# Issue order around the norms: deferred value evacuation, ordering edges on weight splits and Strassen sums, transposed broadcast, and a single-slice pair norm

A Trainium2 kernel in Tile, reviewed for correctness before it was run.

## The reference

~~~python
import jax
import jax.numpy as jnp
from jax import lax
import numpy as np
D_MODEL = 1024
BATCH = 1
SEQ = 512
DEPTH = 2
N_A_LAYERS = DEPTH // 2
N_B_LAYERS = DEPTH - N_A_LAYERS
HEAD_DIM = 64
MIX_WIDTH = D_MODEL
MEM_HEADS = 4
MEM_WIDTH = MEM_HEADS * HEAD_DIM
MAIN_WIDTH = MIX_WIDTH - MEM_WIDTH
CHUNK = 128
A_GROUPS = 6
A_GROUP_DIM = MAIN_WIDTH // A_GROUPS
FOX_HEADS = MAIN_WIDTH // HEAD_DIM
Q_BLOCK = 128
N_MEM = 256
D_FF = -(-8 * D_MODEL // (3 * 256)) * 256
RMS_EPS = 1e-6
LN_EPS = 1e-5
FORGET_BIAS = 4.0
kernel_name = "yoco_gmlp_fox_memory_hybrid"
def rmsnorm(x, g):
    xf = x.astype(jnp.float32)
    y = xf * lax.rsqrt(jnp.mean(xf * xf, axis=-1, keepdims=True) + RMS_EPS)
    return (y * g.astype(jnp.float32)).astype(x.dtype)
def layernorm(x, g, b):
    xf = x.astype(jnp.float32)
    mu = jnp.mean(xf, axis=-1, keepdims=True)
    xc = xf - mu
    y = xc * lax.rsqrt(jnp.mean(xc * xc, axis=-1, keepdims=True) + LN_EPS)
    return (y * g.astype(jnp.float32) + b.astype(jnp.float32)).astype(x.dtype)
def memory_attention(q_mem, mem_n, w_mem_kv):
    B, S, _ = q_mem.shape
    M = mem_n.shape[1]
    k, v = jnp.split(mem_n @ w_mem_kv, 2, axis=-1)
    q = q_mem.reshape(B, S, MEM_HEADS, HEAD_DIM)
    k = k.reshape(B, M, MEM_HEADS, HEAD_DIM)
    v = v.reshape(B, M, MEM_HEADS, HEAD_DIM)
    logits = jnp.einsum('bshd,bmhd->bhsm', q, k).astype(jnp.float32) * (HEAD_DIM ** -0.5)
    p = jax.nn.softmax(logits, axis=-1).astype(v.dtype)
    o = jnp.einsum('bhsm,bmhd->bshd', p, v)
    return o.reshape(B, S, MEM_WIDTH)
def chunked_spatial_gating(u, v, w_s, b_s, ln_g, ln_b):
    B, S, _ = u.shape
    u = jax.nn.gelu(u)
    v = layernorm(jax.nn.gelu(v), ln_g, ln_b)
    nc = S // CHUNK
    vc = v.reshape(B, nc, CHUNK, A_GROUPS, A_GROUP_DIM)
    mask = jnp.tril(jnp.ones((CHUNK, CHUNK), dtype=bool))
    w = jnp.where(mask[None], w_s, jnp.zeros((), w_s.dtype))
    s = jnp.einsum('gts,bcsgd->bctgd', w, vc) + b_s.T[None, None, :, :, None]
    return u * s.reshape(B, S, MAIN_WIDTH)
def forgetting_attention(q, k, v, log_f):
    B, S, H, Dh = q.shape
    c = jnp.cumsum(log_f, axis=1)
    cT = c.transpose(0, 2, 1)
    nb = S // Q_BLOCK
    qb = q.reshape(B, nb, Q_BLOCK, H, Dh).transpose(1, 0, 2, 3, 4)
    cb = cT.reshape(B, H, nb, Q_BLOCK).transpose(2, 0, 1, 3)
    kpos = jnp.arange(S)
    scale = Dh ** -0.5
    def block(args):
        i, qi, ci = args
        qpos = i * Q_BLOCK + jnp.arange(Q_BLOCK)
        logits = jnp.einsum('bthd,bshd->bhts', qi, k).astype(jnp.float32) * scale
        logits = logits + ci[..., :, None] - cT[..., None, :]
        mask = kpos[None, :] <= qpos[:, None]
        logits = jnp.where(mask, logits, -jnp.inf)
        p = jax.nn.softmax(logits, axis=-1).astype(v.dtype)
        return jnp.einsum('bhts,bshd->bthd', p, v)
    o = lax.map(block, (jnp.arange(nb), qb, cb))
    return o.transpose(1, 0, 2, 3, 4).reshape(B, S, H * Dh)
def setup_inputs(seed: int = 0) -> dict:
    key = jax.random.key(seed)
    ks = jax.random.split(key, 24)
    f32 = jnp.float32
    def dense(k, shape, fan_in):
        return jax.random.normal(k, shape, f32) * (fan_in ** -0.5)
    def gain(k, shape):
        return 1.0 + 0.05 * jax.random.normal(k, shape, f32)
    x = jax.random.normal(ks[0], (BATCH, SEQ, D_MODEL), f32)
    mem = jax.random.normal(ks[1], (BATCH, N_MEM, D_MODEL), f32)
    w_shared_kv = jnp.concatenate([
        dense(ks[19], (D_MODEL, 2 * MAIN_WIDTH), D_MODEL),
        0.1 * dense(ks[20], (D_MODEL, FOX_HEADS), D_MODEL)], axis=-1)
    return {
        'x': x,
        'mem': mem,
        'ln_mix_pre': gain(ks[2], (DEPTH, D_MODEL)),
        'ln_mix_post': gain(ks[3], (DEPTH, D_MODEL)),
        'ln_ffn_pre': gain(ks[4], (DEPTH, D_MODEL)),
        'ln_ffn_post': gain(ks[5], (DEPTH, D_MODEL)),
        'ln_mem': gain(ks[6], (DEPTH, D_MODEL)),
        'w_mem_kv': dense(ks[7], (DEPTH, D_MODEL, 2 * MEM_WIDTH), D_MODEL),
        'w_out': dense(ks[8], (DEPTH, MIX_WIDTH, D_MODEL), MIX_WIDTH),
        'w_ffn_gate': dense(ks[9], (DEPTH, D_MODEL, D_FF), D_MODEL),
        'w_ffn_up': dense(ks[10], (DEPTH, D_MODEL, D_FF), D_MODEL),
        'w_ffn_down': dense(ks[11], (DEPTH, D_FF, D_MODEL), D_FF),
        'w_in_a': dense(ks[12], (N_A_LAYERS, D_MODEL, 2 * MAIN_WIDTH + MEM_WIDTH), D_MODEL),
        'w_spatial': dense(ks[13], (N_A_LAYERS, A_GROUPS, CHUNK, CHUNK), CHUNK),
        'b_spatial': 1.0 + 0.05 * jax.random.normal(ks[14], (N_A_LAYERS, A_GROUPS, CHUNK), f32),
        'ln_v_g': gain(ks[15], (N_A_LAYERS, MAIN_WIDTH)),
        'ln_v_b': 0.02 * jax.random.normal(ks[16], (N_A_LAYERS, MAIN_WIDTH), f32),
        'ln_shared': gain(ks[17], (D_MODEL,)),
        'w_shared_kv': w_shared_kv,
        'b_forget': FORGET_BIAS + 0.1 * jax.random.normal(ks[18], (FOX_HEADS,), f32),
        'w_in_b': dense(ks[21], (N_B_LAYERS, D_MODEL, MAIN_WIDTH + MEM_WIDTH), D_MODEL),
    }
def reference(x, mem, ln_mix_pre, ln_mix_post, ln_ffn_pre, ln_ffn_post, ln_mem,
              w_mem_kv, w_out, w_ffn_gate, w_ffn_up, w_ffn_down, w_in_a,
              w_spatial, b_spatial, ln_v_g, ln_v_b, ln_shared, w_shared_kv,
              b_forget, w_in_b):
    B, S, _ = x.shape
    h = x
    k_s = v_s = log_f_s = None
    for layer in range(DEPTH):
        a = rmsnorm(h, ln_mix_pre[layer])
        mem_n = rmsnorm(mem, ln_mem[layer])
        if layer < N_A_LAYERS:
            proj = a @ w_in_a[layer]
            u = proj[..., :MAIN_WIDTH]
            v = proj[..., MAIN_WIDTH:2 * MAIN_WIDTH]
            q_mem = proj[..., 2 * MAIN_WIDTH:]
            main = chunked_spatial_gating(u, v, w_spatial[layer], b_spatial[layer],
                                          ln_v_g[layer], ln_v_b[layer])
        else:
            if layer == N_A_LAYERS:
                s_in = rmsnorm(h, ln_shared)
                kvf = s_in @ w_shared_kv
                k_s = kvf[..., :MAIN_WIDTH].reshape(B, S, FOX_HEADS, HEAD_DIM)
                v_s = kvf[..., MAIN_WIDTH:2 * MAIN_WIDTH].reshape(B, S, FOX_HEADS, HEAD_DIM)
                log_f_s = jax.nn.log_sigmoid(kvf[..., 2 * MAIN_WIDTH:].astype(jnp.float32)
                                             + b_forget.astype(jnp.float32))
            proj = a @ w_in_b[layer - N_A_LAYERS]
            q = proj[..., :MAIN_WIDTH].reshape(B, S, FOX_HEADS, HEAD_DIM)
            q_mem = proj[..., MAIN_WIDTH:]
            main = forgetting_attention(q, k_s, v_s, log_f_s)
        mixed = jnp.concatenate([main, memory_attention(q_mem, mem_n, w_mem_kv[layer])], axis=-1)
        h = h + rmsnorm(mixed @ w_out[layer], ln_mix_post[layer])
        f = rmsnorm(h, ln_ffn_pre[layer])
        f = (jax.nn.silu(f @ w_ffn_gate[layer]) * (f @ w_ffn_up[layer])) @ w_ffn_down[layer]
        h = h + rmsnorm(f, ln_ffn_post[layer])
    return h
_drawn_inputs = setup_inputs
def setup_inputs(seed=0):
    import zlib
    import numpy as np
    out = dict(_drawn_inputs(seed))
    spreads = {}
    factors = {'ln_mem': 5.18,
     'ln_v_b': 5.969,
     'b_forget': 28.472,
     'b_spatial': 2.788,
     'ln_v_g': 4.021,
     'ln_shared': 8.0}
    for name, (base, spread) in spreads.items():
        noise = np.random.default_rng([zlib.crc32(name.encode()), seed]).standard_normal(out[name].shape)
        drawn = base * np.exp(spread * noise) if base else spread * noise
        out[name] = jnp.asarray(drawn.astype(out[name].dtype))
    for name, factor in factors.items():
        out[name] = (out[name] * factor).astype(out[name].dtype)
    return out
~~~

## The kernel before

This version passed the check below.

Parts that the change does not touch are left out, as marked.

~~~python
from contextlib import ExitStack
import concourse.bass as bass
import concourse.tile as tile
from concourse import mybir
from concourse._compat import with_exitstack
F32 = mybir.dt.float32
F32R = mybir.dt.float32r
BF16 = mybir.dt.bfloat16
AF = mybir.ActivationFunctionType
ALU = mybir.AluOpType
AX = mybir.AxisListType
PSUM = bass.MemoryType.PSUM
P = 128
T = 512
D = 1024
KT = 8
TB = T // P
NMEM = 256
MAIN = 768
NG = 6
HID = 22
HEADS = 12
MH = 4
RMS_EPS = 1e-6
LN_EPS = 1e-5
NEG = -1.0e30
G_MIX_PRE, G_MIX_POST, G_FFN_PRE, G_FFN_POST, G_MEM, G_SHARED = 0, 2, 4, 6, 8, 10
HALVES = ((0, 256), (256, 512))
FULL = (0, 512)
ORDER = (6, 7, 0, 1, 2, 3, 4, 5)
@with_exitstack
def hybrid(ctx: ExitStack, tc: tile.TileContext, i: dict, out: bass.AP):
    nc = tc.nc
    cp = ctx.enter_context(tc.tile_pool(name="const", bufs=1))
    ap = ctx.enter_context(tc.tile_pool(name="acts", bufs=36))
    yp = ctx.enter_context(tc.tile_pool(name="plain", bufs=12))
    tp = ctx.enter_context(tc.tile_pool(name="temps", bufs=4))
    wp = ctx.enter_context(tc.tile_pool(name="weights", bufs=4))
    sp = ctx.enter_context(tc.tile_pool(name="small", bufs=8))
    pp = ctx.enter_context(tc.tile_pool(name="psum", bufs=3, space=PSUM))
    n_of = {}
    last_load, last_exp = [None], [None]
    def name(s):
        n_of[s] = n_of.get(s, 0) + 1
        return f"{s}_{n_of[s]}"
    def act(s, dt=F32R, shape=(P, T)):
        return ap.tile(list(shape), dt, tag="a", name=name(s))
    def plain(s, shape=(P, T), dt=F32):
        return yp.tile(list(shape), dt, tag="y", name=name(s))
    def prob(s, shape=(P, T)):
        return tp.tile(list(shape), F32, tag="p", name=name(s), bufs=6)
    def temp(s, shape=(P, T), tag="t", bufs=4, dt=F32):
        return tp.tile(list(shape), dt, tag=tag, name=name(s), bufs=bufs)
    def small(s, n=4, dt=F32):
        return sp.tile([P, n], dt, tag=f"s{n}", name=name(s))
    def ps(tag, shape=(P, T), s="ps"):
        return pp.tile(list(shape), F32, tag=tag, name=name(s), bufs=2 if tag == "tr" else 3)
    V, A, PE, G = nc.vector, nc.scalar, nc.tensor, nc.gpsimd
    def zeros():
        t = plain("zeros", dt=BF16)
        V.memset(t, 0.0)
        return t
    def idle(n, t, behind=None):
        def run():
            o = ps("tr", s="idle")
            for _ in range(n):
                PE.matmul(o, t[:, :P], t, start=True, stop=True)
        if behind is None:
            return run()
        with tc.issue_after(behind.ins):
            run()
    zero = zeros()
    idle(10, zero)
    gains = cp.tile([P, 11 * 8 + 8], F32, name="gains")
    nc.scalar.dma_start(gains, i["gains"])
    def gain(block, k):
        c = block * KT + k
        return gains[:, c : c + 1]
    ident = cp.tile([P, P], F32, name="ident")
    tmp = temp("ones")
    V.memset(tmp, 1.0)
    G.affine_select(out=ident, in_=tmp[:, :P], pattern=[[1, P]], compare_op=ALU.is_equal,
                    fill=0.0, base=0, channel_multiplier=-1)
    tri = cp.tile([P, T], F32R, name="tri")
    G.affine_select(out=tri, in_=tmp, pattern=[[1, T]], compare_op=ALU.is_ge,
                    fill=0.0, base=0, channel_multiplier=-1)
    ident_b = cp.tile([P, P], BF16, name="ident_b")
    V.tensor_copy(ident_b, ident)
    neg_f = temp("neg_f")
    V.memset(neg_f, 0.0)
    G.affine_select(out=neg_f[:, :P], in_=neg_f[:, :P], pattern=[[-1, P]], compare_op=ALU.is_ge,
                    fill=NEG, base=0, channel_multiplier=1)
    neg = cp.tile([P, P], BF16, name="neg")
    V.tensor_copy(neg, neg_f[:, :P])
    avg = cp.tile([P, 1], F32, name="avg")
    V.memset(avg, 1.0 / D)
    mhalf = cp.tile([P, 4], F32, name="mhalf")
    V.memset(mhalf, -0.5)
    rms_eps = cp.tile([P, 1], F32, name="rms_eps")
    V.memset(rms_eps, RMS_EPS)
    early = cp.tile([P, 1], F32, name="early")
    A.activation(early, avg, AF.Copy, scale=2.0)
    def pair_of_parts(n=512, aside=False):
        if aside:
            return act("whi"), act("wlo")
        return (wp.tile([P, 512], F32R, tag="hi", name=name("whi"), bufs=8)[:, :n],
                wp.tile([P, 512], F32R, tag="lo", name=name("wlo"), bufs=8)[:, :n])
    def cut(pair, w):
        return [(pair[0][:, d : d + w], pair[1][:, d : d + w]) for d in range(0, pair[0].shape[1], w)]
    def loaded(src):
        raw = wp.tile([P, 1024], F32, tag="raw", name=name("raw"), bufs=4)
        last_load[0] = nc.sync.dma_start(raw, src)
        return raw
    def prepared(src, shape, eng=None):
        raw = wp.tile([P, 1024], F32, tag="raw", name=name("raw"), bufs=4)
# ... lines 116 to 118 left out
        return weight_parts(raw, shape, eng)
    def weight_parts(raw, shape, eng=None):
        n = shape[0] * shape[1]
        parts = []
# ... lines 123 to 127 left out
    def moving_pair(src, aside=False):
        raw = wp.tile([P, 1024], F32, tag="raw", name=name("raw"), bufs=4)
# ... lines 130 to 132 left out
        for x in range(2):
            hi, lo = (t.rearrange("p (m c) -> p m c", m=4) for t in pair_of_parts(aside=aside))
            split(four[:, :, x, :], hi, lo)
            parts.append((hi, lo))
        return parts
    def out_weights(layer, kp, dh, aside=False):
        return moving_pair(i["w_out"][layer, 4 * dh : 4 * dh + 4, :, 256 * kp : 256 * kp + 256]
                           .rearrange("m p c -> p m c"), aside)
    def down_weights(layer, k, dh, aside=False):
        return moving_pair(i["w_down"][layer, 4 * dh : 4 * dh + 4, :, k : k + 2, :]
                           .rearrange("m p k c -> p m (k c)"), aside)
    def token_products(o, x, w, tb, start, stop):
        c = slice(tb * P, (tb + 1) * P)
        return mm3(o.rearrange("p (m c) -> p m c", c=P), (x[0][:, c], x[1][:, c]), w, start, stop)
    def mm3(o, w, x, start, stop, more=False):
        PE.matmul(o, w[0], x[0], start=start, stop=False, skip_group_check=more)
        PE.matmul(o, w[0], x[1], start=False, stop=False, skip_group_check=more)
        return PE.matmul(o, w[1], x[0], start=False, stop=stop, skip_group_check=more)
    def group(ws, xs, cols, tags, nk=KT, what="ps", after={}, lag=0):
        c0, c1 = cols
        outs = [ps(t, (P, c1 - c0), s=what) for t in tags]
        def step(b, k):
            mm3(outs[b], ws[b][k], (xs[k][0][:, c0:c1], xs[k][1][:, c0:c1]), k == 0, k == nk - 1)
        last = len(ws) - 1
        for k in range(nk):
            for b in range(last):
                step(b, k)
            for x in range(0 if k == lag else k, k + 1) if k >= lag else ():
                step(last, x)
            if k in after:
                after[k]()
        return outs
    def queue(blocks):
        fs, loads = [], {}
        for load, some in blocks:
            loads.setdefault(max(len(fs) - 3, 0), []).append(load)
            fs += some
        def run(n):
            for f in (*loads.get(n, ()), fs[n]):
                f()
        return [lambda n=n: run(n) for n in range(len(fs))]
    def take(pieces, n):
        some = pieces[:n]
        del pieces[:n]
        return some
    def later(src_dst):
        with tc.issue_after(last_load[0].ins):
            for dst, src in src_dst:
                nc.sync.dma_start(dst, src)
    def split(src, hi, lo, eng=None):
        A.copy(hi, src)
        (eng or V).tensor_sub(lo, src, hi)
    def scaled_parts(src, g, hi, lo):
        A.activation(hi, src, AF.Copy, scale=g)
        V.scalar_tensor_tensor(out=lo, in0=src, scalar=g, in1=hi, op0=ALU.mult, op1=ALU.subtract)
    def broadcast(r4, tbs, o, c0):
        for tb in tbs:
            PE.matmul(o[:, tb * P - c0 : (tb + 1) * P - c0], r4[:, tb : tb + 1].to_broadcast([P, P]),
                      ident, start=True, stop=True)
    def rsqrt(dst, src, n):
        G.tensor_tensor(out=dst, in0=src, in1=mhalf[:, :n], op=ALU.pow)
    class Norm:
        def __init__(self, width=T):
            self.r4 = small("r4")
            self.acc, self.width = None, width
        def add(self, src):
            if self.acc is None:
                self.acc = temp("acc", tag="acc", bufs=2)
                A.activation(self.acc, src, AF.Square)
            else:
                sq = temp("sq")
                A.activation(sq, src, AF.Square)
                V.tensor_add(self.acc, self.acc, sq)
        def finish(self, cols):
            c0, c1 = cols
            tbs = range(c0 // P, c1 // P)
            t0, t1 = c0 // P, c1 // P
            st = ps("tr", (P, 4), s="st")
            for tb in tbs:
                some = self.sums(tb, cols)
                for n, sq in enumerate(some):
                    PE.matmul(st[:, tb : tb + 1], sq, avg, start=n == 0, stop=n == len(some) - 1)
            v = small("var")
            V.tensor_scalar_add(v[:, t0:t1], st[:, t0:t1], RMS_EPS)
            rsqrt(self.r4[:, t0:t1], v[:, t0:t1], t1 - t0)
        def sums(self, tb, cols):
            return [self.acc[:, c + tb * P : c + (tb + 1) * P] for c in range(0, T, self.width)]
        def spread(self, cols, dst=None):
            c0, c1 = cols
            rb = ps("tr", (P, c1 - c0), s="rb")
            broadcast(self.r4, range(c0 // P, c1 // P), rb, c0)
            if dst is None:
                return rb
            V.tensor_copy(dst[:, c0:c1], rb)
    class PairNorm(Norm):
        def __init__(self):
            self.r4 = small("r4")
            self.sq = {}
        def pair(self, j, cols):
            c0, c1 = cols
            self.sq[j, cols] = prob("sq", (P, 2, 256))
            A.activation(self.sq[j, cols], h[:, 2 * j : 2 * j + 2, c0:c1], AF.Square)
            if j:
                V.tensor_add(self.sq[0, cols], self.sq[0, cols], self.sq[j, cols])
        def sums(self, tb, cols):
            c = slice(tb * P - cols[0], (tb + 1) * P - cols[0])
            return [self.sq[0, cols][:, x, c] for x in range(2)]
    h = cp.tile([P, KT, T], F32, name="h")
    rbc = cp.tile([P, T], F32, name="rbc")
    def normed_parts(block, k, cols, hi, lo):
        c0, c1 = cols
        scaled_parts(h[:, k, c0:c1], gain(block, k), hi[:, c0:c1], lo[:, c0:c1])
    def parts(s):
        return [(act(f"{s}hi"), act(f"{s}lo")) for _ in range(KT)]
    mem_kv = []
    rmem = cp.tile([P, NMEM], F32, name="rmem")
    r4m = cp.tile([P, 2], F32, name="r4m")
    def load_mem():
        tiles = [plain("mem", (P, 2, NMEM)) for _ in range(KT // 2)]
        for k2, t in enumerate(tiles):
            nc.sync.dma_start(t, i["mem"][:, 2 * k2 : 2 * k2 + 2, :])
        return tiles
    def mem_sums(memt):
        norm = Norm(NMEM)
        for t in memt:
            norm.add(t.rearrange("p a b -> p (a b)"))
        return norm
    def rows(j):
        return slice(64 * j, 64 * j + 64), slice(64 - 64 * j, 128 - 64 * j)
    def stacked(f, cols, q, eng=None):
        c0, c1 = cols
        for j in range(2):
            own, other = rows(j)
            A.copy(q[j][own, c0:c1], f[own, c0:c1])
            (eng or V).tensor_sub(q[j][other, c0:c1], f[own, c0:c1], q[j][own, c0:c1])
    def mem_key_weights(layer):
        return [prepared(i["w_mem_k"][layer, m], (KT, P)) for m in range(2)]
    def mem_inputs(layer, memt):
        xs = []
        for k in range(KT):
            t = act("mparts", shape=(P, 2, NMEM))
            scaled_parts(memt[k // 2][:, k % 2, :], gain(G_MEM + layer, k), t[:, 0, :], t[:, 1, :])
            xs.append((t[:, 0, :], t[:, 1, :]))
        return xs
    def mem_project(layer, xs, wk):
        keys = []
        wv = [prepared(i["w_mem_v"][layer, kh], (4, 256)) for kh in range(2)]
        for m in range(2):
            [o] = group([wk[m]], xs, (0, NMEM), ["mm"])
            kf = temp("memk", (P, NMEM))
            V.tensor_mul(kf, o, rmem)
            for j in range(2):
                own, other = rows(j)
                both = act("memk", shape=(P, 2, NMEM))
                A.copy(both[own, 0, :], kf[own, :])
                V.tensor_sub(both[own, 1, :], kf[own, :], both[own, 0, :])
                if layer:
# ... lines 290 to 321 left out
    class Softmax:
        def __init__(self):
            self.nmx, self.sm = small("nmx"), small("sm")
            self.p, self.tr = {}, {}
        def weigh(self, tb, lg, p):
            c = slice(tb, tb + 1)
            V.reduce_max(out=self.nmx[:, c], in_=lg, axis=AX.X, negate=True)
            last_exp[0] = A.activation(p, lg, AF.Exp, bias=self.nmx[:, c], accum_out=self.sm[:, c])
            self.p[tb] = p
        def norm(self, tb):
# ... lines 332 to 334 left out
            for x in (tb + 1, tb):
                V.tensor_scalar_mul(self.p[x], self.p[x], self.sm[:, x : x + 1])
        def turn(self, n, pieces):
            tr = ps("tr", s="tr")
            hi, lo = temp("pT", dt=F32R), temp("pT", dt=F32R)
# ... lines 340 to 368 left out
    class FoxHead(Softmax):
        TURNS = ((0,), (1, 3), (2,))
# ... lines 371 to 374 left out
        def logits(self, tb):
# ... lines 376 to 386 left out
            at = 384 if tb == 0 else 0
            self.weigh(tb, lg[:, :n], (self.beside if tb == 0 else self.room)[:, at : at + n])
        def transpose(self, b):
            self.turn(b, [self.p[tb][:, sb * P : (sb + 1) * P] for sb in self.TURNS[b] for tb in range(sb, TB)])
        def values(self, b):
            if b == 0:
                self.o = ps("mm", s="o")
            at = 0
            for sb in self.TURNS[b]:
                n = T - sb * P
                v = self.vals[:, sb, self.j, :, :].rearrange("p a b -> p (a b)")
                for x, part in enumerate(self.tr[b]):
                    PE.matmul(self.o[:, sb * P :], v, part[:, at : at + n],
                              start=(sb, x) == (0, 0), stop=(sb, x) == (2, 1))
                at += n
            if b == 2:
                return join(self.o, self.dst, self.pr, self.j)
    def attend(heads, before={}, between={}):
        steps = ("T0", "S3", "F0", "T1", "S2", "N3", "F1", "V0", "S1", "N2", "T2", "F2", "S0", "N1", "V1", "N0",
                 "F3", "V2", "F4")
        r, late = None, []
        for n, u in enumerate(list(heads) + [None]):
            more = list(between.get(n, ()))
            due = [len(more) * (x + 1) // 5 for x in range(5)]
            ahead = list(before.get(n, ()))
            done = 0
            for what in steps:
                x = int(what[1])
                if what[0] == "F":
                    for f in late + ahead[:1] + more[done : due[x]]:
                        f()
                    late, ahead = [], ahead[1:]
                    done = due[x]
                elif what[0] in "SN":
                    if u:
                        (u.logits if what[0] == "S" else u.norm)(x)
                elif r and x in r.blocks:
                    rest = (r.transpose if what[0] == "T" else r.values)(x)
                    if rest:
                        late.append(rest)
            assert not ahead
            r = u
        for f in late:
            f()
    def mem_heads(layer, q, mixed):
        heads = [MemHead(layer, pr, j, q, mixed) for pr in range(2) for j in range(2)]
        return heads
    def layer_a():
        a = parts("a")
        pre = Norm()
        wq, raws = ([], []), [wp.tile([P, 1024], F32, tag="raw", name=name("raw"), bufs=4) for _ in range(2)]
        def query_weights(m, c0, c1):
            last_load[0] = nc.sync.dma_start(raws[m][:, c0:c1], i["w_a_q"][m][:, c0:c1])
            for c in range(c0, c1, 512):
                pair = pair_of_parts()
                split(raws[m][:, c : c + 512], *pair)
                wq[m].extend(cut(pair, P))
        def tokens(k0, k1):
            nc.sync.dma_start(h[:, k0:k1, :], i["x"][:, k0:k1, :])
            for k in range(k0, k1):
                normed_parts(G_MIX_PRE, k, FULL, *a[k])
        query_weights(0, 0, 512)
        tokens(0, 1)
        query_weights(1, 0, 1024)
        tokens(1, 2)
        tokens(2, 4)
        query_weights(0, 512, 1024)
        tokens(4, 6)
        tokens(6, 8)
        vg = {}
        def value_block(j):
            w, o = [], []
            def load():
                for kh in range(2):
                    w.extend(prepared(i["w_a_v"][j, kh], (4, 256)))
            def piece(tk, kh):
                if kh == 0:
                    o.append(ps("mm", (P, 256), s="v"))
                c = slice(tk * P, (tk + 1) * P)
                for k in range(4 * kh, 4 * kh + 4):
                    mm3(o[tk], (a[k][0][:, c], a[k][1][:, c]), w[k], k == 0, k == KT - 1)
                if kh:
                    if tk % 2 == 0:
                        vg[j, tk // 2] = plain("vg", (P, 2, 256))
                    A.activation(vg[j, tk // 2][:, tk % 2, :], o[tk], AF.Copy, scale=pre.r4[:, tk : tk + 1])
            return load, [lambda tk=tk, kh=kh: piece(tk, kh) for tk in range(TB) for kh in range(2)]
        with tc.tile_pool(name="sgu", bufs=1) as lp:
            bsp = lp.tile([P, NG, P], F32, name="bsp")
            fill = queue([value_block(j) for j in range(3)])
            outs = [ps(t) for t in ("mm", "lg")]
            for k in range(KT):
                for o, w in zip(outs, wq):
                    end = mm3(o, w[k], a[k], k == 0, k == KT - 1)
                    if k == 0:
                        idle(2, zero, end)
            for f in take(fill, 1):
                f()
            for k in range(KT):
                pre.add(h[:, k, :])
            for cols in HALVES:
                pre.finish(cols)
            memt = load_mem()
            for f in take(fill, 1):
                f()
            for cols in HALVES:
                pre.spread(cols, rbc)
            qf = [plain("q") for _ in range(2)]
            for f, o in zip(qf, outs):
                V.scalar_tensor_tensor(out=f, in0=o, scalar=0.125, in1=rbc, op0=ALU.mult, op1=ALU.mult)
            norm = mem_sums(memt)
            for f in take(fill, 3):
                f()
            xs = mem_inputs(0, memt)
            wk = mem_key_weights(0)
            for f in take(fill, 2):
                f()
            norm.finish((0, NMEM))
            for f in take(fill, 1):
                f()
            norm.spread((0, NMEM), rmem)
            V.tensor_copy(r4m, norm.r4[:, :2])
            q = [(act("q"), act("q")) for _ in range(2)]
            for f, pair in zip(qf, q):
                stacked(f, FULL, pair)
            mem_kv.append(mem_project(0, xs, wk))
            mixed = [None] * KT
            attend(mem_heads(0, q, mixed), between={n: take(fill, c) for n, c in enumerate((4, 4, 4, 4))})
            with tc.issue_after(last_exp[0].ins):
                for vt in vg.values():
                    A.activation(vt, vt, AF.Gelu_apprx_tanh)
            vrows = lp.tile([2 * NG, P], F32, name="vrows")
            vcols = lp.tile([P, 2 * NG], F32, name="vcols")
            later([(vrows[n * NG : (n + 1) * NG, :], i[x].rearrange("(g d) -> g d", g=NG))
                   for n, x in enumerate(("ln_v_g", "ln_v_b"))])
            later([(bsp.rearrange("p a b -> p (a b)"), i["b_sp"].partition_broadcast(P))])
            wsf = wp.tile([P, 1024], F32, tag="raw", name="wsf", bufs=4)
            later([(wsf[:, :MAIN].rearrange("p (a b) -> p a b", a=NG), i["w_sp"])])
            G.affine_select(out=wsf[:, :MAIN].rearrange("p (a b) -> p a b", a=NG),
                            in_=wsf[:, :MAIN].rearrange("p (a b) -> p a b", a=NG), pattern=[[0, NG], [1, P]],
                            compare_op=ALU.is_ge, fill=0.0, base=0, channel_multiplier=-1)
            us, vp = [], {}
            mv = lp.tile([P, TB, 2], F32, name="mv")
            rv = small("rv")
            wu = []
            def gate_inputs(m):
                while len(wu) < min(m + 2, NG):
                    wu.append(prepared(i["w_a_u"][len(wu)], (KT, P)))
                [o] = group([wu[m]], a, FULL, ["mm"])
                us.append(plain("u"))
                V.tensor_mul(us[m], o, rbc)
                A.activation(us[m], us[m], AF.Gelu_apprx_tanh)
            def stats():
                for tk in range(TB):
                    st = sp.tile([P, 3, 6], F32, tag="bn", name=name("bn"))
                    for j in range(3):
                        V.bn_stats(out=st[:, j, :], in_=vg[j, tk // 2][:, tk % 2, :])
                    V.bn_aggr(out=mv[:, tk, :], in_=st)
                V.tensor_scalar_add(rv, mv[:, :, 1], LN_EPS)
                rsqrt(rv, rv, 4)
            def normed(j):
                for tp2 in range(2):
                    vt = vg[j, tp2]
                    for n in range(2):
                        tk = 2 * tp2 + n
                        V.tensor_scalar(out=vt[:, n, :], in0=vt[:, n, :], scalar1=mv[:, tk, 0:1],
                                        scalar2=rv[:, tk : tk + 1], op0=ALU.subtract, op1=ALU.mult)
                    hi, lo = act("vhi", shape=(P, 2, 256)), act("vlo", shape=(P, 2, 256))
                    split(vt, hi, lo)
                    vp[j, tp2] = (hi, lo)
# ... lines 556 to 600 left out
        return mix_tail(0, mixed, ys)
    def tail_of(xs, load, ys, eps=None, last=False):
        ws = {}
        nk = len(xs)
        ss, v, r = small("ss", 12), small("v"), small("r")
        def tail(tb, halfway=None):
            if not ws:
                for dh in range(2):
# ... lines 609 to 614 left out
            for n, (dh, m0, m1) in enumerate(at):
# ... lines 616 to 626 left out
                if n == len(at) - 1:
                    V.scalar_tensor_tensor(out=v[:, c], in0=one, scalar=run, in1=eps[:, c] if eps is not None else rms_eps,
                                           op0=ALU.add, op1=ALU.add)
                elif n:
                    V.tensor_add(two, run, one)
# ... lines 632 to 637 left out
            if final:
                for m in (0, 2):
                    cols = slice(m * P, (m + 2) * P)
                    V.tensor_scalar_mul(ys[tb][1][:, cols], ys[tb][1][:, cols], r[:, c])
                    A.activation(ys[tb][0][:, cols], ys[tb][0][:, cols], AF.Copy, scale=r[:, c])
                return end
            for y in ys[tb]:
                A.activation(y, y, AF.Copy, scale=r[:, c])
        return tail, ys
    def turned(ys, k, tbs, out):
        for n, tb in enumerate(tbs):
            PE.transpose(out[:, n * P : (n + 1) * P], ys[tb][k // 4][:, k % 4 * P : (k % 4 + 1) * P], ident)
    def residual(o, k, cols, post):
        c0, c1 = cols
        V.scalar_tensor_tensor(out=h[:, k, c0:c1], in0=o, scalar=gain(post, k), in1=h[:, k, c0:c1],
                               op0=ALU.mult, op1=ALU.add)
    def out_part(layer, mixed):
        ys = [[None] * 2 for _ in range(TB)]
        def block(dh):
            w, o = [], []
            def load():
                for kp in range(2):
                    w.extend(out_weights(layer, kp, dh))
            def piece(tb, n):
                if n == 0:
                    o.append(ps("mm", s="y"))
                for k in range(2 * n, 2 * n + 2):
                    token_products(o[tb], mixed[ORDER[k]], w[k], tb, k == 0, k == 3)
                if n == 1:
                    ys[tb][dh] = plain("y")
                    A.copy(ys[tb][dh], o[tb])
            return load, [lambda tb=tb, n=n: piece(tb, n) for tb in range(TB) for n in range(2)]
        return ys, [block(dh) for dh in range(2)]
    def mix_tail(layer, mixed, ys):
        return tail_of([mixed[k] for k in ORDER[4:]], lambda kp, dh, aside: out_weights(layer, 2 + kp, dh, aside), ys)
    def boundary(phase, post, pre, nnorm, dst, block, evac, scaled=None):
        tail, ys = phase
        h0, h1 = HALVES
        xs = {} if scaled is not None else parts("xs")
        def turn(half, pairs):
            cols = HALVES[half]
            c0, c1 = cols
            for j in pairs:
                tr = ps("tr", s="yt")
                for x in range(2):
                    turned(ys, 2 * j + x, (2 * half, 2 * half + 1), tr[:, 256 * x : 256 * x + 256])
                for x in range(2):
                    residual(tr[:, 256 * x : 256 * x + 256], 2 * j + x, cols, post)
                    if scaled is None:
                        normed_parts(pre, 2 * j + x, cols, *xs[2 * j + x])
                if scaled is not None:
                    scaled[j, half] = plain("hs", (P, 2, 256))
                    for x in range(2):
                        A.activation(scaled[j, half][:, x, :], h[:, 2 * j + x, c0:c1], AF.Copy,
                                     scale=gain(pre, 2 * j + x))
                    xs[j, half] = pair_parts("xs", scaled[j, half])
                nnorm.pair(j, cols)
        def inputs(half):
            if scaled is not None:
                return [tuple(t[:, k % 2, :] for t in xs[k // 2, half]) for k in range(KT)]
            c0, c1 = HALVES[half]
            return [tuple(t[:, c0:c1] for t in xs[k]) for k in range(KT)]
        for tb in range(3):
            tail(tb)
        turn(0, range(2))
        tail(3, lambda: turn(0, (2,)))
        turn(0, (3,))
        ws = [block(n) for n in range(4)]
        outs = group(ws, inputs(0), h0, ["mm", "lg"] * 2, lag=4,
                     after={3: lambda: turn(1, range(2)), 5: lambda: turn(1, range(2, 4))})
        nnorm.finish(h0)
        nnorm.spread(h0, dst)
        evac(outs, h0)
        outs = group(ws[:2], inputs(1), h0, ["mm", "lg"])
        nnorm.finish(h1)
        outs += group(ws[2:], inputs(1), h0, ["mm", "lg"])
        def close():
            nnorm.spread(h1, dst)
            evac(outs, h1)
        return xs, close
    def pair_parts(s, src, room=None):
        hi, lo = room or [act(f"{s}{n}", shape=(P, 2, 256)) for n in ("hi", "lo")]
        split(src, hi, lo)
        return hi, lo
    def combined(xs, scaled, xp):
        t3, d2, t4 = [], [], []
        for j in range(2):
            b11, b12, b21, b22 = (scaled[x] for x in ((j, 0), (j, 1), (j + 2, 0), (j + 2, 1)))
            V.tensor_sub(b11, b11, b12)
            V.tensor_sub(b12, b22, b12)
            t3.append(pair_parts("t3", b12))
            V.scalar_tensor_tensor(out=b22, in0=b11, scalar=-1.0, in1=b22, op0=ALU.mult, op1=ALU.subtract)
            d2.append(pair_parts("d2", b22))
            V.scalar_tensor_tensor(out=b21, in0=b22, scalar=-1.0, in1=b21, op0=ALU.mult, op1=ALU.subtract)
            t4.append(pair_parts("t4", b21, [xp.tile([P, 2, 256], F32R, tag="t4", name=name("t4")) for _ in range(2)]))
        def end():
            for j in range(2):
                split(scaled[j, 0], *xs[j, 1])
        halves = lambda pairs: [tuple(t[:, x, :] for t in p) for p in pairs for x in range(2)]
        quadrant = lambda j, half: halves([xs[j, half], xs[j + 1, half]])
        return (quadrant(0, 0), halves(t3), quadrant(2, 0), halves(d2), halves(t4), quadrant(2, 1), quadrant(0, 1)), end
    class Seven:
        def __init__(self, xs, src, tag, rows):
# ... lines 741 to 744 left out
            self.q = ps(tag, (P, 256), s="e")
            self.s1, self.s2 = prob("s1"), prob("s2")
        def parts(self, src):
            pair = pair_of_parts()
            split(src, *pair)
            return pair
        def sums(self):
            a11, a12, a21, a22 = self.a
            self.s3 = temp("s3")
# ... lines 754 to 758 left out
            V.tensor_add(a12, a11, a12)
        def product(self, o, w, n, more=False):
            for k, w in enumerate(cut(w, P)):
                mm3(o, w, self.xs[n][k], k == 0 and not more, k == KT // 2 - 1, more)
        def run(self, what):
            a11, a12, a21, a22 = self.a
            left, right = (slice(*c) for c in HALVES)
            s1, s2 = self.s1, self.s2
            if what == 1:
                self.product(self.p, self.w1, 0)
                A.copy(s1[:, left], self.p)
            elif what == 2:
                self.product(self.x[:, left], self.w2, 2)
            elif what == 3:
                self.product(self.x[:, right], self.parts(a12), 5)
            elif what == 4:
                self.product(self.q, self.parts(a22), 4, True)
            elif what == 5:
                self.product(self.p, self.parts(a21), 6, True)
                A.copy(s1[:, right], self.p)
            elif what == 6:
                self.product(self.p, self.parts(a11), 3, True)
                A.copy(s2[:, left], self.p)
            else:
                self.product(self.q, self.parts(self.s3), 1)
                A.copy(s2[:, right], self.q)
        def end(self):
            left, right = (slice(*c) for c in HALVES)
            s1, s2 = self.s1, self.s2
            V.tensor_add(s2[:, left], self.q, s2[:, left])
            V.tensor_add(s2[:, right], self.p, s2[:, right])
            self.rows(1, s2)
            V.tensor_add(s1, self.x, s1)
            self.rows(0, s1)
    def sevens(pair, plain_first):
        if not plain_first:
            for make in pair:
                u = make()
                u.sums()
                for n in (1, 7, 2, 6, 4, 3, 5):
                    u.run(n)
                u.end()
            return
        us = []
        for make in pair:
            us.append(make())
            us[-1].sums()
            for n in (1, 2, 3):
                us[-1].run(n)
        for some in ((7, 6), (4, 5)):
            for u in us:
                for n in some:
                    u.run(n)
        for u in us:
            u.end()
    def feed_forward(layer, phase, xp, meanwhile=None):
        nnorm = PairNorm()
        rb = rbc
        groups = ((2, 8), (8, 14), (14, 18), (18, 22))
        def hidden(gate, up, f, cols):
# ... lines 819 to 826 left out
            split(ff[:, :n], f[0][:, c0:c1], f[1][:, c0:c1])
        gates = [None, None]
        def gate_rows(row, g):
            V.tensor_mul(g, g, rb)
            A.activation(g, g, AF.Silu, scale=-1.0 if row else 1.0)
            gates[row] = g
        def up_rows(row, u, fs):
            if row:
                V.scalar_tensor_tensor(out=u, in0=u, scalar=-1.0, in1=gates[1], op0=ALU.mult, op1=ALU.mult)
            else:
                V.tensor_mul(u, u, gates[0])
            split(u, *fs[len(fs) - 2 + row])
        fs = [(act("fhi"), act("flo")) for _ in range(2)]
        def first(n):
            return prepared(i["w_up" if n % 2 else "w_gate"][layer, n // 2], (KT, P))
        def evac_first(outs, cols):
            for m in range(2):
                hidden(outs[2 * m], outs[2 * m + 1], fs[m], cols)
        scaled = {}
        a, close = boundary(phase, G_MIX_POST + layer, G_FFN_PRE + layer, nnorm, rb, first, evac_first, scaled)
# ... lines 847 to 886 left out
    def layer_b(phase, fp):
# ... lines 888 to 898 left out
        first = (6, 7, 0, 1)
        def evac_first(outs, cols):
            for m, o in zip(first, outs):
                queries(m, o, cols)
# ... lines 903 to 910 left out
        split_vals = [fp.tile([P, TB, 2, 2, 64], F32R, name=f"vals{n}") for n in range(2)]
# ... lines 912 to 928 left out
        def value_block(j):
            w, o = [], []
            def load():
                for kh in range(2):
                    w.extend(prepared(i["w_v"][j, kh], (4, 256)))
            def piece(tk, kh):
                if kh == 0:
                    o.append(ps("mm", (P, 256), s="v"))
# ... lines 937 to 946 left out
        wf = wp.tile([P, KT, HEADS], F32, tag="wf", name="wf", bufs=1)
        wfs = wp.tile([P, KT, 2, HEADS], F32R, tag="wfs", name="wfs", bufs=1)
# ... lines 949 to 961 left out
        bf = cp.tile([P, HEADS], F32, name="bf")
        later([(bf, i["b_f"].partition_broadcast(P))])
        def fsmall(s, dt=F32):
            return sp.tile([P, TB, HEADS], dt, tag="fs", name=name(s), bufs=10)
# ... lines 966 to 992 left out
        cc = tp.tile([P, T], F32R, tag="acc", name="cc", bufs=2)
# ... lines 994 to 1042 left out
    with tc.tile_pool(name="ffn0", bufs=4) as xp:
        phase = feed_forward(0, phase, xp, memory())
    with tc.tile_pool(name="fox", bufs=1) as fp:
        phase = layer_b(phase, fp)
    with tc.tile_pool(name="ffn1", bufs=4) as xp:
# ... lines 1048 to 1071 left out
def kernel(**inputs):
# ... lines 1073 to 1108 left out
    aps = {n[3:]: nc.dram_tensor(n, a.shape, mybir.dt.from_np(a.dtype), kind="ExternalInput").ap()
           for n, a in arrays.items()}
    out = nc.dram_tensor("out", (P, KT, T), F32, kind="ExternalOutput").ap()
# ... lines 1112 to 1117 left out
~~~

## The change

The change aims to keep the tensor engine fed at the start of layer A and at the phase boundaries. Value products start before the first norm is ready, and their PSUM results are evacuated once `pre.r4` exists. Ordering edges on the scalar and vector engines keep squares, weight splits and Strassen sums from overtaking more urgent work. The norm broadcast becomes a PE transpose, and the pair norm folds its two halves on the vector engine so that each token block needs one sum product.

~~~diff
--- before.py
+++ after.py
@@ -1,5 +1,5 @@
-from contextlib import ExitStack
+from contextlib import ExitStack, contextmanager
 import concourse.bass as bass
 import concourse.tile as tile
 from concourse import mybir
 from concourse._compat import with_exitstack
@@ -38,9 +38,9 @@
     wp = ctx.enter_context(tc.tile_pool(name="weights", bufs=4))
     sp = ctx.enter_context(tc.tile_pool(name="small", bufs=8))
     pp = ctx.enter_context(tc.tile_pool(name="psum", bufs=3, space=PSUM))
     n_of = {}
-    last_load, last_exp = [None], [None]
+    last_load, last_exp, last_parts = [None], [None], [None, None]
     def name(s):
         n_of[s] = n_of.get(s, 0) + 1
         return f"{s}_{n_of[s]}"
     def act(s, dt=F32R, shape=(P, T)):
@@ -179,17 +179,21 @@
         with tc.issue_after(last_load[0].ins):
             for dst, src in src_dst:
                 nc.sync.dma_start(dst, src)
     def split(src, hi, lo, eng=None):
-        A.copy(hi, src)
-        (eng or V).tensor_sub(lo, src, hi)
+        last_parts[:] = A.copy(hi, src), (eng or V).tensor_sub(lo, src, hi)
     def scaled_parts(src, g, hi, lo):
-        A.activation(hi, src, AF.Copy, scale=g)
-        V.scalar_tensor_tensor(out=lo, in0=src, scalar=g, in1=hi, op0=ALU.mult, op1=ALU.subtract)
+        last_parts[:] = (A.activation(hi, src, AF.Copy, scale=g),
+                         V.scalar_tensor_tensor(out=lo, in0=src, scalar=g, in1=hi, op0=ALU.mult, op1=ALU.subtract))
+    @contextmanager
+    def behind(some):
+        with ExitStack() as s:
+            for ins in some:
+                s.enter_context(tc.issue_after(ins.ins))
+            yield
     def broadcast(r4, tbs, o, c0):
         for tb in tbs:
-            PE.matmul(o[:, tb * P - c0 : (tb + 1) * P - c0], r4[:, tb : tb + 1].to_broadcast([P, P]),
-                      ident, start=True, stop=True)
+            PE.transpose(o[:, tb * P - c0 : (tb + 1) * P - c0], r4[:, tb : tb + 1].to_broadcast([P, P]), ident)
     def rsqrt(dst, src, n):
         G.tensor_tensor(out=dst, in0=src, in1=mhalf[:, :n], op=ALU.pow)
     class Norm:
         def __init__(self, width=T):
@@ -231,13 +235,15 @@
         def pair(self, j, cols):
             c0, c1 = cols
             self.sq[j, cols] = prob("sq", (P, 2, 256))
             A.activation(self.sq[j, cols], h[:, 2 * j : 2 * j + 2, c0:c1], AF.Square)
+            t = self.sq[0, cols]
             if j:
-                V.tensor_add(self.sq[0, cols], self.sq[0, cols], self.sq[j, cols])
+                V.tensor_add(t, t, self.sq[j, cols])
+            if j == KT // 2 - 1:
+                V.tensor_add(t[:, 0, :], t[:, 0, :], t[:, 1, :])
         def sums(self, tb, cols):
-            c = slice(tb * P - cols[0], (tb + 1) * P - cols[0])
-            return [self.sq[0, cols][:, x, c] for x in range(2)]
+            return [self.sq[0, cols][:, 0, tb * P - cols[0] : (tb + 1) * P - cols[0]]]
     h = cp.tile([P, KT, T], F32, name="h")
     rbc = cp.tile([P, T], F32, name="rbc")
     def normed_parts(block, k, cols, hi, lo):
         c0, c1 = cols
@@ -433,8 +439,9 @@
         return heads
     def layer_a():
         a = parts("a")
         pre = Norm()
+        pre.done = False
         wq, raws = ([], []), [wp.tile([P, 1024], F32, tag="raw", name=name("raw"), bufs=4) for _ in range(2)]
         def query_weights(m, c0, c1):
             last_load[0] = nc.sync.dma_start(raws[m][:, c0:c1], i["w_a_q"][m][:, c0:c1])
             for c in range(c0, c1, 512):
@@ -452,9 +459,10 @@
         tokens(2, 4)
         query_weights(0, 512, 1024)
         tokens(4, 6)
         tokens(6, 8)
-        vg = {}
+        last_a = tuple(last_parts)
+        vg, evacs = {}, []
         def value_block(j):
             w, o = [], []
             def load():
                 for kh in range(2):
@@ -465,11 +473,16 @@
                 c = slice(tk * P, (tk + 1) * P)
                 for k in range(4 * kh, 4 * kh + 4):
                     mm3(o[tk], (a[k][0][:, c], a[k][1][:, c]), w[k], k == 0, k == KT - 1)
                 if kh:
-                    if tk % 2 == 0:
-                        vg[j, tk // 2] = plain("vg", (P, 2, 256))
-                    A.activation(vg[j, tk // 2][:, tk % 2, :], o[tk], AF.Copy, scale=pre.r4[:, tk : tk + 1])
+                    evacs.append(lambda: evacuate(tk))
+                if pre.done:
+                    while evacs:
+                        evacs.pop(0)()
+            def evacuate(tk):
+                if tk % 2 == 0:
+                    vg[j, tk // 2] = plain("vg", (P, 2, 256))
+                A.activation(vg[j, tk // 2][:, tk % 2, :], o[tk], AF.Copy, scale=pre.r4[:, tk : tk + 1])
             return load, [lambda tk=tk, kh=kh: piece(tk, kh) for tk in range(TB) for kh in range(2)]
         with tc.tile_pool(name="sgu", bufs=1) as lp:
             bsp = lp.tile([P, NG, P], F32, name="bsp")
             fill = queue([value_block(j) for j in range(3)])
@@ -478,32 +491,29 @@
                 for o, w in zip(outs, wq):
                     end = mm3(o, w[k], a[k], k == 0, k == KT - 1)
                     if k == 0:
                         idle(2, zero, end)
-            for f in take(fill, 1):
-                f()
-            for k in range(KT):
-                pre.add(h[:, k, :])
-            for cols in HALVES:
-                pre.finish(cols)
+            def pieces(n):
+                for f in take(fill, n):
+                    f()
+            with behind(last_a):
+                for k in range(KT):
+                    pre.add(h[:, k, :])
+            pieces(3)
+            pre.finish(FULL)
+            pre.done = True
             memt = load_mem()
-            for f in take(fill, 1):
-                f()
-            for cols in HALVES:
-                pre.spread(cols, rbc)
+            pieces(1)
+            pre.spread(FULL, rbc)
             qf = [plain("q") for _ in range(2)]
             for f, o in zip(qf, outs):
                 V.scalar_tensor_tensor(out=f, in0=o, scalar=0.125, in1=rbc, op0=ALU.mult, op1=ALU.mult)
             norm = mem_sums(memt)
-            for f in take(fill, 3):
-                f()
+            pieces(1)
             xs = mem_inputs(0, memt)
             wk = mem_key_weights(0)
-            for f in take(fill, 2):
-                f()
             norm.finish((0, NMEM))
-            for f in take(fill, 1):
-                f()
+            pieces(3)
             norm.spread((0, NMEM), rmem)
             V.tensor_copy(r4m, norm.r4[:, :2])
             q = [(act("q"), act("q")) for _ in range(2)]
             for f, pair in zip(qf, q):
@@ -671,8 +681,9 @@
     def mix_tail(layer, mixed, ys):
         return tail_of([mixed[k] for k in ORDER[4:]], lambda kp, dh, aside: out_weights(layer, 2 + kp, dh, aside), ys)
     def boundary(phase, post, pre, nnorm, dst, block, evac, scaled=None):
         tail, ys = phase
+        phase_parts = []
         h0, h1 = HALVES
         xs = {} if scaled is not None else parts("xs")
         def turn(half, pairs):
             cols = HALVES[half]
@@ -698,15 +709,17 @@
             c0, c1 = HALVES[half]
             return [tuple(t[:, c0:c1] for t in xs[k]) for k in range(KT)]
         for tb in range(3):
             tail(tb)
+            phase_parts = phase_parts or tuple(last_parts)
         turn(0, range(2))
         tail(3, lambda: turn(0, (2,)))
         turn(0, (3,))
-        ws = [block(n) for n in range(4)]
-        outs = group(ws, inputs(0), h0, ["mm", "lg"] * 2, lag=4,
-                     after={3: lambda: turn(1, range(2)), 5: lambda: turn(1, range(2, 4))})
-        nnorm.finish(h0)
+        with behind(phase_parts):
+            ws = [block(n) for n in range(4)]
+        outs = group(ws, inputs(0), h0, ["mm", "lg"] * 2, lag=3,
+                     after={3: lambda: turn(1, range(2)), 5: lambda: turn(1, range(2, 4)),
+                            6: lambda: nnorm.finish(h0)})
         nnorm.spread(h0, dst)
         evac(outs, h0)
         outs = group(ws[:2], inputs(1), h0, ["mm", "lg"])
         nnorm.finish(h1)
@@ -787,15 +800,18 @@
             s1, s2 = self.s1, self.s2
             V.tensor_add(s2[:, left], self.q, s2[:, left])
             V.tensor_add(s2[:, right], self.p, s2[:, right])
             self.rows(1, s2)
-            V.tensor_add(s1, self.x, s1)
+            end = V.tensor_add(s1, self.x, s1)
             self.rows(0, s1)
+            ended[0] = end
+    ended = [None]
     def sevens(pair, plain_first):
         if not plain_first:
             for make in pair:
                 u = make()
-                u.sums()
+                with behind(ended):
+                    u.sums()
                 for n in (1, 7, 2, 6, 4, 3, 5):
                     u.run(n)
                 u.end()
             return
~~~

## The check

The check is the build for the chip, then a run in the instruction-level simulator with its race detector on. The run must end, and the outputs must be finite and agree with the reference within bounds. The ways it can end:

A. it passes
B. a data race: two accesses to the same memory (SBUF, PSUM or DRAM) that nothing orders, a PSUM bank conflict among them
C. a semaphore race: a wait that different increments can meet, or an increment or clear that is not ordered with a wait and can change what the wait sees
D. deadlock or hang: instructions wait on each other for ever, whether the build finds the cycle, the simulator stops, or the run times out
E. NaN or inf turns up in an output or on the way
F. wrong values: finite, but they differ from the reference by more than the check allows
G. a read of memory that was never written or still holds another tile's data, or an access out of bounds
H. the build refuses the kernel: no space, an operand or instruction that the hardware rules do not allow, or a check of the builder such as low-precision accumulation
I. the chip stops the program with an error

## The review, before the run

**PSUM slots in `layer_a` (highest risk).** Evacuation is now deferred, so banks stay live longer. Tag "mm" has 3 buffers. `outs` takes one "mm" and one "lg".
- `pieces(3)` runs (tk0,kh0), (tk0,kh1), (tk1,kh0). That opens two value tiles, so "mm" is exactly full.
- `pre.finish(FULL)` and `pre.spread(FULL, rbc)` use only tag "tr", which has 2 buffers. Its idle tiles have no reader, so they free after their matmuls.
- `pieces(1)` runs (tk1,kh1), needs no new bank, and with `pre.done` set it pops evacuations 0 and 1.
- The fourth "mm" request is (tk2,kh0). It is traced after both evacuations and after `qf` reads `outs[0]`. No cycle forms.

**Deferred closures.** `evacs.append(lambda: evacuate(tk))` captures `tk` as a parameter of `piece`, so it is not a late-bound loop variable. `o` and `j` belong to the same `value_block`. Evacuation reads `pre.r4` only after `finish` is traced, so the dependency is recorded.

**Piece count.** Before: 1+1+3+2+1 = 8, then 16 in `attend`. Now: 3+1+1+3 = 8, then 16. All 24 run. `queue` places the loads at pieces 0, 5 and 13. Piece 5 still follows `mem_key_weights(0)`, so the order of "raw", "hi" and "lo" tiles is unchanged. Block 1's splits wait for block 0's pieces 5 to 7, which do not need block 1. The order of plain tiles is also unchanged: `memt`, `vg[0,0]`, `qf`, `vg[0,1]`.

**Ordering edges.** Every `behind` edge points to an instruction traced earlier on the same engine.
- `last_a` is captured right after `tokens(6, 8)`, so it holds the k=7 parts.
- `phase_parts` is captured after `tail(0)`, which loads its weights under `if not ws`. Those splits need slots freed by earlier products. None of them needs the boundary's `ws`.
- `behind(ended)` holds a Strassen block's sums behind the previous block's `V.tensor_add(s1, self.x, s1)`, which depends only on that earlier block.

No slot needed by an edge's target is released only by an instruction held by that edge.

**Least trusted place.** `ended = [None]` would fail on `ins.ins` if the first `sevens` call had `plain_first` false. The call site is not shown. The plain order runs products 1, 2 and 3 on untransformed quadrants while `combined` prepares the others, so it fits the first pair after the boundary. Its `u.end()` calls then fill `ended`. Two nested `issue_after` contexts are also new here. The other uses shown enter one at a time.

**Transpose broadcast.** The old matmul gave out[m,n] = r4[n]. `PE.transpose` of the [P,P] broadcast gives the same values. Input, identity and PSUM output are all fp32, and `turned` already transposes fp32 with `ident` into column slices of one bank. The stationary operand already had a zero step. Four 128-column outputs fill one 2 KiB bank for `FULL`. The slices are disjoint and none accumulates, so clearing the written-bits does no harm.

**Pair norm.** For each half, j runs 0, 1, 2, 3: `turn(0, range(2))`, then j=2 inside `tail(3)`, then j=3. Half 1 runs at k=3 and k=5. The fold at `j == KT // 2 - 1` comes last, and `sums` then reads slice 0 only. `finish(h0)` at k=6 needs only half 0, which is complete before the group. `finish(h1)` follows the second group. The "p" tag holds the two accumulators plus transient squares, within 6 buffers.

**`finish(FULL)`.** `st` has 4 columns, and `mhalf[:, :4]` and `r4[:, 0:4]` match. All four columns are written before use.

**`lag=3`.** At k=3 the last block runs steps 0 to 3, then one step per k. All 8 steps occur, with start at 0 and stop at 7.

**Numerics.** Only the order of fp32 additions changes. The transpose moves values.

**Races.** All new accesses go through Tile tiles, so each cross-engine dependency is tracked.

A 0.90, B 0.01, C 0.01, D 0.03, E 0.005, F 0.01, G 0.005, H 0.025, I 0.005

Forecast: A

## The result

The version passed the check. It also gave the right result on a Trainium2 chip.

## An earlier try

An earlier version of this change read memory that it had not written, or went out of bounds:

~~~text
RuntimeError: Attempt to read data for sbuf tensor r4_1_134 (id: 38) accessed memory that's uninitialized
~~~

From that version to this one:

~~~diff
--- before.py
+++ after.py
@@ -434,18 +434,19 @@
             r = u
         for f in late:
             f()
     def mem_heads(layer, q, mixed):
         heads = [MemHead(layer, pr, j, q, mixed) for pr in range(2) for j in range(2)]
         return heads
     def layer_a():
         a = parts("a")
         pre = Norm()
+        pre.done = False
         wq, raws = ([], []), [wp.tile([P, 1024], F32, tag="raw", name=name("raw"), bufs=4) for _ in range(2)]
         def query_weights(m, c0, c1):
             last_load[0] = nc.sync.dma_start(raws[m][:, c0:c1], i["w_a_q"][m][:, c0:c1])
             for c in range(c0, c1, 512):
                 pair = pair_of_parts()
                 split(raws[m][:, c : c + 512], *pair)
                 wq[m].extend(cut(pair, P))
         def tokens(k0, k1):
             nc.sync.dma_start(h[:, k0:k1, :], i["x"][:, k0:k1, :])
@@ -454,54 +455,60 @@
         query_weights(0, 0, 512)
         tokens(0, 1)
         query_weights(1, 0, 1024)
         tokens(1, 2)
         tokens(2, 4)
         query_weights(0, 512, 1024)
         tokens(4, 6)
         tokens(6, 8)
         last_a = tuple(last_parts)
-        vg = {}
+        vg, evacs = {}, []
         def value_block(j):
             w, o = [], []
             def load():
                 for kh in range(2):
                     w.extend(prepared(i["w_a_v"][j, kh], (4, 256)))
             def piece(tk, kh):
                 if kh == 0:
                     o.append(ps("mm", (P, 256), s="v"))
                 c = slice(tk * P, (tk + 1) * P)
                 for k in range(4 * kh, 4 * kh + 4):
                     mm3(o[tk], (a[k][0][:, c], a[k][1][:, c]), w[k], k == 0, k == KT - 1)
                 if kh:
-                    if tk % 2 == 0:
-                        vg[j, tk // 2] = plain("vg", (P, 2, 256))
-                    A.activation(vg[j, tk // 2][:, tk % 2, :], o[tk], AF.Copy, scale=pre.r4[:, tk : tk + 1])
+                    evacs.append(lambda: evacuate(tk))
+                if pre.done:
+                    while evacs:
+                        evacs.pop(0)()
+            def evacuate(tk):
+                if tk % 2 == 0:
+                    vg[j, tk // 2] = plain("vg", (P, 2, 256))
+                A.activation(vg[j, tk // 2][:, tk % 2, :], o[tk], AF.Copy, scale=pre.r4[:, tk : tk + 1])
             return load, [lambda tk=tk, kh=kh: piece(tk, kh) for tk in range(TB) for kh in range(2)]
         with tc.tile_pool(name="sgu", bufs=1) as lp:
             bsp = lp.tile([P, NG, P], F32, name="bsp")
             fill = queue([value_block(j) for j in range(3)])
             outs = [ps(t) for t in ("mm", "lg")]
             for k in range(KT):
                 for o, w in zip(outs, wq):
                     end = mm3(o, w[k], a[k], k == 0, k == KT - 1)
                     if k == 0:
                         idle(2, zero, end)
             def pieces(n):
                 for f in take(fill, n):
                     f()
             with behind(last_a):
                 for k in range(KT):
                     pre.add(h[:, k, :])
-            pieces(2)
+            pieces(3)
             pre.finish(FULL)
+            pre.done = True
             memt = load_mem()
-            pieces(2)
+            pieces(1)
             pre.spread(FULL, rbc)
             qf = [plain("q") for _ in range(2)]
             for f, o in zip(qf, outs):
                 V.scalar_tensor_tensor(out=f, in0=o, scalar=0.125, in1=rbc, op0=ALU.mult, op1=ALU.mult)
             norm = mem_sums(memt)
             pieces(1)
             xs = mem_inputs(0, memt)
             wk = mem_key_weights(0)
             norm.finish((0, NMEM))
~~~

## Why

**Reading `pre.r4` (settled by the earlier try).** `pre` is the first `Norm`, so its `small("r4")` gets the name `r4_1`, the tensor in the error message. The earlier try called `pieces(2)` before `pre.finish(FULL)`. Those two pieces are (tk 0, kh 0) and (tk 0, kh 1). The second one issued `A.activation(..., scale=pre.r4[:, tk : tk + 1])` at once, before any code had written `r4`. Dependencies follow the order in which the code traces accesses, so that read had no earlier writer to wait for.

The present version separates the product from its evacuation. `evacs.append(lambda: evacuate(tk))` only stores the work, and `if pre.done:` releases it. `pre.done = True` stands after `pre.finish(FULL)`, whose `rsqrt(self.r4[:, t0:t1], ...)` writes all four columns. The first evacuation is therefore traced after its writer. Setting the flag before `pieces(3)`, or dropping the test `if pre.done:`, would bring the early read back (not run).

**The closure.** `tk` is a parameter of `piece`, so each stored lambda keeps its own token block. `o` and `j` belong to one call of `value_block`. A stored lambda over a loop variable that had since moved on would not evacuate its own block (not run).

**PSUM slots.** Deferral keeps value tiles alive longer. Tag "mm" has three buffers. `outs` holds one, and `pieces(3)` opens two more, for tk 0 and tk 1. The tag is then full.
- `pieces(1)` is (tk 1, kh 1). It opens no PSUM tile and pops both evacuations.
- The next new "mm" tile is for (tk 2, kh 0). In code order it comes after both evacuations and after `qf` has read `outs[0]`.

Five pieces before `finish` would ask for a fourth tile while all three releasing reads lay later in the code (not run). Whether the scheduler could reorder its way out of that is not settled.

**Loads.** Eight pieces run before `attend` in both versions. The second block's load sits at piece index 5, still after `mem_key_weights(0)`, so weight tiles are first written in the same order.

**Ordering edges.** `last_a`, `phase_parts` and `ended` all name instructions traced earlier, and `issue_after` acts only on that instruction's engine. By the code shown, none of those targets depends on an instruction the edge holds back. `ended = [None]` would raise on `ins.ins` if a transformed pair came first. The build went through, so every such call came after a `u.end()`.

**The pair norm.** The fold at `j == KT // 2 - 1` is right only if j = 3 comes last in each half. `turn` gives 0 and 1, then 2, then 3 for half 0, and `range(2)` then `range(2, 4)` for half 1. `nnorm.finish(h0)` at k = 6 needs half 0 only, which is complete before the group. A pair traced after j = 3 would have half of its squares left out of slice 0 (not run).

**The broadcast.** The input has in[p, m] = r4[p], so its transpose is out[m, n] = r4[n], as the old product with `ident` gave. For `FULL`, four slices share one bank. The Trainium skill, page "PSUM — Partial Sum Buffer", says that a starting matmul clears written-bits over the bank but not the data. No product accumulates into that tile.

**Not settled.** No run isolates the edges, the lag, the fold or the transpose. The earlier try also differs in the `pieces` counts, so whether the deferral alone would have passed is not shown. No timing is shown.

## On a chip

A simulator pass leaves open what real PSUM state and timing do: by the Trainium skill, page "PSUM — Partial Sum Buffer", data and written-bits persist from one kernel to the next. The chip run shown gave the right result; whether the new issue order saves time rests on nothing shown.

## The review in hindsight

The forecast was right. The step that decided it was "Evacuation reads `pre.r4` only after `finish` is traced, so the dependency is recorded", together with the count that (tk1,kh1) "pops evacuations 0 and 1" once `pre.done` is set. The earlier try failed at exactly that access.

The low weight on letter G was borne out, but the argument behind it was brief. The review put PSUM slots first, named `ended = [None]` as the least trusted place, and gave letter G 0.005. The change moves two more value pieces ahead of `pre.finish(FULL)`, and the old `piece` body read `pre.r4` in its second half. This made a read before the write a near failure, as the earlier try shows, guarded by one flag. The review gave it one sentence and did not quote `if pre.done:` or the position of `pre.done = True`.

The `ended` worry was rightly stated as a condition on a call site left out, and the passing build closes it.

## What to carry to other kernels

When work is moved ahead of the code that computes one of its operands, list every operand of the moved instructions and find its writer in trace order. A framework that derives dependencies from traced accesses does not by itself make a read wait for a write traced later. If the consuming half is deferred, check that the release flag is set after the writer, that the deferred closure binds its own indices, and that the tiles held open in the meantime fit their slots.
